# Start-up constant loads split across two DMA queues and semaphores, and the mixer-constant arithmetic on the vector engine moved into the prologue

A Trainium2 kernel in raw Bass, reviewed for correctness before it was run.

## The reference

~~~python
import jax, jax.numpy as jnp
from jax import lax
import numpy as np
D_MODEL = 2048
BATCH = 1
SEQ = 256
DEPTH = 2
MIX_WIDTH = D_MODEL
EPS = 1e-6
LRU_WIDTH = MIX_WIDTH // 2
LRU_BLOCKS = 8
LRU_BLOCK_W = LRU_WIDTH // LRU_BLOCKS
CONV_W = 4
LRU_C = 8.0
MLSTM_WIDTH = MIX_WIDTH // 2
MLSTM_HEADS = 4
MLSTM_DV = MLSTM_WIDTH // MLSTM_HEADS
MLSTM_DK = MLSTM_DV // 2
MLSTM_QK = MLSTM_HEADS * MLSTM_DK
MLSTM_CHUNK = 128
AB_IN = 2 * LRU_WIDTH + 2 * MLSTM_QK + 2 * MLSTM_WIDTH + 2 * MLSTM_HEADS
SB_HEADS = 16
SB_HEAD_DIM = MIX_WIDTH // SB_HEADS
SB_BLOCK = 128
FFN_HIDDEN = ((8 * D_MODEL // 3 + 255) // 256) * 256
kernel_name = "hybrid_rglru_mlstm_stickbreaking_adaln"
def rmsnorm(x, g):
    xf = x.astype(jnp.float32)
    y = xf * lax.rsqrt(jnp.mean(xf * xf, axis=-1, keepdims=True) + EPS)
    return (y * g.astype(jnp.float32)).astype(x.dtype)
def causal_depthwise_conv(x, w, b):
    C = x.shape[-1]
    y = lax.conv_general_dilated(x, w[:, None, :], window_strides=(1,), padding=[(CONV_W - 1, 0)],
                                 dimension_numbers=("NWC", "WIO", "NWC"), feature_group_count=C)
    return y + b
def _linear_recurrence_combine(e1, e2):
    a1, b1 = e1
    a2, b2 = e2
    return a1 * a2, a2 * b1 + b2
def rglru(x, gate_w, gate_b, lam):
    B, S, _ = x.shape
    xb = x.reshape(B, S, LRU_BLOCKS, LRU_BLOCK_W)
    g = jnp.einsum("bsnd,gnde->gbsne", xb, gate_w).reshape(2, B, S, LRU_WIDTH) + gate_b[:, None, None, :]
    r = jax.nn.sigmoid(g[0])
    i = jax.nn.sigmoid(g[1])
    log_a = LRU_C * r * jax.nn.log_sigmoid(lam)
    a = jnp.exp(log_a)
    u = jnp.sqrt(-jnp.expm1(2.0 * log_a)) * (i * x)
    _, h = lax.associative_scan(_linear_recurrence_combine, (a, u), axis=1)
    return h
def mlstm_chunkwise(q, k, v, ig, fg):
    B, S, H, _ = q.shape
    L = MLSTM_CHUNK
    NC = S // L
    def chunks(t):
        t = t.reshape((B, NC, L, H) + t.shape[3:])
        return jnp.moveaxis(jnp.moveaxis(t, 1, 0), 3, 2)
    qc = chunks(q)
    kc = chunks(k * (MLSTM_DK ** -0.5))
    vc = chunks(v)
    lic = chunks(ig)
    lfc = chunks(jax.nn.log_sigmoid(fg))
    causal = jnp.tril(jnp.ones((L, L), dtype=bool))
    def step(carry, xs):
        C, n, m = carry
        qb, kb, vb, li, lf = xs
        bcum = jnp.cumsum(lf, axis=-1)
        Dm = jnp.where(causal, bcum[..., :, None] - bcum[..., None, :] + li[..., None, :], -jnp.inf)
        m_inter = bcum + m[..., None]
        m_t = jnp.maximum(m_inter, jnp.max(Dm, axis=-1))
        w_intra = jnp.exp(Dm - m_t[..., None])
        w_inter = jnp.exp(m_inter - m_t)
        s = jnp.einsum("bhtd,bhsd->bhts", qb, kb) * w_intra
        num = jnp.einsum("bhts,bhsv->bhtv", s, vb) + w_inter[..., None] * jnp.einsum("bhvd,bhtd->bhtv", C, qb)
        den = jnp.sum(s, axis=-1) + w_inter * jnp.einsum("bhd,bhtd->bht", n, qb)
        h = num / jnp.maximum(jnp.abs(den), jnp.exp(-m_t))[..., None]
        b_last = bcum[..., -1]
        gk = b_last[..., None] - bcum + li
        m_new = jnp.maximum(b_last + m, jnp.max(gk, axis=-1))
        decay = jnp.exp(b_last + m - m_new)
        wk = jnp.exp(gk - m_new[..., None])
        C_new = decay[..., None, None] * C + jnp.einsum("bhs,bhsv,bhsd->bhvd", wk, vb, kb)
        n_new = decay[..., None] * n + jnp.einsum("bhs,bhsd->bhd", wk, kb)
        return (C_new, n_new, m_new), h
    init = (jnp.zeros((B, H, MLSTM_DV, MLSTM_DK), jnp.float32),
            jnp.zeros((B, H, MLSTM_DK), jnp.float32),
            jnp.zeros((B, H), jnp.float32))
    _, hs = lax.scan(step, init, (qc, kc, vc, lic, lfc))
    return jnp.transpose(hs, (1, 0, 3, 2, 4)).reshape(B, S, H, MLSTM_DV)
def rglru_mlstm_mixer(h, w_in, w_out, conv_w, conv_b, gate_w, gate_b, lam, m_gate_b, m_norm_g):
    B, S, _ = h.shape
    f32 = jnp.float32
    proj = (h @ w_in).astype(f32)
    cuts = np.cumsum([LRU_WIDTH, LRU_WIDTH, MLSTM_QK, MLSTM_QK, MLSTM_WIDTH, MLSTM_WIDTH, MLSTM_HEADS])
    xa, ya, q, k, v, o, ig, fg = jnp.split(proj, cuts, axis=-1)
    xa = causal_depthwise_conv(xa, conv_w.astype(f32), conv_b.astype(f32))
    out_a = rglru(xa, gate_w.astype(f32), gate_b.astype(f32), lam.astype(f32)) * jax.nn.gelu(ya)
    mgb = m_gate_b.astype(f32)
    hb = mlstm_chunkwise(q.reshape(B, S, MLSTM_HEADS, MLSTM_DK), k.reshape(B, S, MLSTM_HEADS, MLSTM_DK),
                         v.reshape(B, S, MLSTM_HEADS, MLSTM_DV), ig + mgb[0], fg + mgb[1])
    hb = hb * lax.rsqrt(jnp.mean(hb * hb, axis=-1, keepdims=True) + EPS)
    hb = hb * m_norm_g.astype(f32).reshape(MLSTM_HEADS, MLSTM_DV)
    out_b = hb.reshape(B, S, MLSTM_WIDTH) * jax.nn.sigmoid(o)
    mix = jnp.concatenate([out_a, out_b], axis=-1).astype(h.dtype)
    return mix @ w_out
def _stick_breaking_block(qb, kp, vp, start):
    z = jnp.einsum("bhtd,bhsd->bhts", qb, kp) * (SB_HEAD_DIM ** -0.5)
    t_idx = start + jnp.arange(qb.shape[2])
    s_idx = jnp.arange(kp.shape[2])
    mask = s_idx[None, :] < t_idx[:, None]
    log_omb = jnp.where(mask, -jax.nn.softplus(z), 0.0)
    rev = lax.cumsum(log_omb, axis=3, reverse=True)
    log_A = jax.nn.log_sigmoid(z) + (rev - log_omb)
    A = jnp.where(mask, jnp.exp(log_A), 0.0)
    return jnp.einsum("bhts,bhsd->bhtd", A, vp)
def stick_breaking_mixer(h, w_qkv, w_out):
    B, S, _ = h.shape
    qkv = (h @ w_qkv).astype(jnp.float32).reshape(B, S, 3, SB_HEADS, SB_HEAD_DIM)
    qkv = jnp.transpose(qkv, (2, 0, 3, 1, 4))
    q, k, v = qkv[0], qkv[1], qkv[2]
    outs = []
    for start in range(0, S, SB_BLOCK):
        end = start + SB_BLOCK
        outs.append(_stick_breaking_block(q[:, :, start:end], k[:, :, :end], v[:, :, :end], start))
    o = jnp.concatenate(outs, axis=2)
    o = jnp.transpose(o, (0, 2, 1, 3)).reshape(B, S, SB_HEADS * SB_HEAD_DIM).astype(h.dtype)
    return o @ w_out
def swiglu(h, w1, w3, w2):
    return (jax.nn.silu(h @ w1) * (h @ w3)) @ w2
def setup_inputs(seed: int = 0) -> dict:
    key = jax.random.key(seed)
    ks = jax.random.split(key, 24)
    f32 = jnp.float32
    ne, no = (DEPTH + 1) // 2, DEPTH // 2
    def nrm(k, shape, scale):
        return jax.random.normal(k, shape, f32) * scale
    u = jax.random.uniform(ks[13], (ne, LRU_WIDTH), f32, 0.9, 0.999)
    mlstm_gate_b = jnp.stack([nrm(ks[14], (ne, MLSTM_HEADS), 0.1),
                              jax.random.uniform(ks[15], (ne, MLSTM_HEADS), f32, 3.0, 6.0)], axis=1)
    return {
        "x": nrm(ks[0], (BATCH, SEQ, D_MODEL), 1.0),
        "c": nrm(ks[1], (BATCH, D_MODEL), 1.0),
        "ada_w": nrm(ks[2], (DEPTH, 2, D_MODEL, 3 * D_MODEL), 0.5 * D_MODEL ** -0.5),
        "ada_b": nrm(ks[3], (DEPTH, 2, 3 * D_MODEL), 0.02),
        "norm_g": 1.0 + nrm(ks[4], (DEPTH, 2, D_MODEL), 0.02),
        "final_g": 1.0 + nrm(ks[5], (D_MODEL,), 0.02),
        "ffn_w1": nrm(ks[6], (DEPTH, D_MODEL, FFN_HIDDEN), D_MODEL ** -0.5),
        "ffn_w3": nrm(ks[7], (DEPTH, D_MODEL, FFN_HIDDEN), D_MODEL ** -0.5),
        "ffn_w2": nrm(ks[8], (DEPTH, FFN_HIDDEN, D_MODEL), FFN_HIDDEN ** -0.5),
        "ab_w_in": nrm(ks[9], (ne, D_MODEL, AB_IN), D_MODEL ** -0.5),
        "ab_w_out": nrm(ks[10], (ne, MIX_WIDTH, D_MODEL), MIX_WIDTH ** -0.5),
        "lru_conv_w": nrm(ks[11], (ne, CONV_W, LRU_WIDTH), CONV_W ** -0.5),
        "lru_conv_b": nrm(ks[12], (ne, LRU_WIDTH), 0.02),
        "lru_gate_w": nrm(ks[16], (ne, 2, LRU_BLOCKS, LRU_BLOCK_W, LRU_BLOCK_W), LRU_BLOCK_W ** -0.5),
        "lru_gate_b": nrm(ks[17], (ne, 2, LRU_WIDTH), 0.02),
        "lru_lambda": jnp.log(u) - jnp.log1p(-u),
        "mlstm_gate_b": mlstm_gate_b,
        "mlstm_norm_g": 1.0 + nrm(ks[18], (ne, MLSTM_WIDTH), 0.02),
        "sb_w_qkv": nrm(ks[19], (no, D_MODEL, 3 * SB_HEADS * SB_HEAD_DIM), D_MODEL ** -0.5),
        "sb_w_out": nrm(ks[20], (no, SB_HEADS * SB_HEAD_DIM, D_MODEL), (SB_HEADS * SB_HEAD_DIM) ** -0.5),
    }
def reference(x, c, ada_w, ada_b, norm_g, final_g, ffn_w1, ffn_w3, ffn_w2,
              ab_w_in, ab_w_out, lru_conv_w, lru_conv_b, lru_gate_w, lru_gate_b, lru_lambda,
              mlstm_gate_b, mlstm_norm_g, sb_w_qkv, sb_w_out):
    c_act = jax.nn.silu(c)
    for layer in range(DEPTH):
        j = layer // 2
        shift, scale, gate = jnp.split(c_act @ ada_w[layer, 0] + ada_b[layer, 0], 3, axis=-1)
        hn = rmsnorm(x, norm_g[layer, 0]) * (1.0 + scale[:, None, :]) + shift[:, None, :]
        if layer % 2 == 0:
            y = rglru_mlstm_mixer(hn, ab_w_in[j], ab_w_out[j], lru_conv_w[j], lru_conv_b[j],
                                  lru_gate_w[j], lru_gate_b[j], lru_lambda[j],
                                  mlstm_gate_b[j], mlstm_norm_g[j])
        else:
            y = stick_breaking_mixer(hn, sb_w_qkv[j], sb_w_out[j])
        x = x + gate[:, None, :] * y
        shift, scale, gate = jnp.split(c_act @ ada_w[layer, 1] + ada_b[layer, 1], 3, axis=-1)
        hn = rmsnorm(x, norm_g[layer, 1]) * (1.0 + scale[:, None, :]) + shift[:, None, :]
        x = x + gate[:, None, :] * swiglu(hn, ffn_w1[layer], ffn_w3[layer], ffn_w2[layer])
    return rmsnorm(x, final_g)
_drawn_inputs = setup_inputs
def setup_inputs(seed=0):
    import zlib
    import numpy as np
    out = dict(_drawn_inputs(seed))
    spreads = {}
    factors = {'norm_g': 4.498,
     'final_g': 7.544,
     'lru_conv_b': 8.0,
     'lru_gate_b': 8.0,
     'mlstm_norm_g': 27.36}
    for name, (base, spread) in spreads.items():
        noise = np.random.default_rng([zlib.crc32(name.encode()), seed]).standard_normal(out[name].shape)
        drawn = base * np.exp(spread * noise) if base else spread * noise
        out[name] = __import__('jax').numpy.asarray(drawn.astype(out[name].dtype))
    for name, factor in factors.items():
        out[name] = (out[name] * factor).astype(out[name].dtype)
    return out
~~~

## The kernel before

This version passed the check below.

Parts that the change does not touch are left out, as marked.

~~~python
from contextlib import ExitStack
import concourse.bass as bass
from concourse import mybir
ALU = mybir.AluOpType
ACT = mybir.ActivationFunctionType
AX = mybir.AxisListType
F32 = mybir.dt.float32
F32R = mybir.dt.float32r
P = 128
T = 256
D = 2048
KT = D // P
FFN = 5632
FT = FFN // P
EPS = 1e-6
HM = 4
DK = 128
DV = 256
DH = 128
LT = 8
LRU_C = 8.0
GROUPS = [16, 16, 12]
CH = 4
HALF = D // 2
HK = KT // 2
NEVER = -1e30
CREDIT = 4
EARLY = 2 * KT
UP = [2 * n // CH for n in GROUPS]
DOWN = KT // CH
FFN_BODIES = sum(UP) + DOWN * len(GROUPS)
# ... lines 32 to 37 left out
BODIES = FFN1 + FFN_BODIES
LAST_UPDATE = [None, OUT0, FFN0 + FFN_BODIES - DOWN, OUT1, BODIES - DOWN]
UPDATES = {"out0": 0, "down0": KT, "out1": KT * 4, "down1": KT * 5}
STORED = {"x_branch": (0, 4, 0, 4, 1.0), "y_branch": (8, 4, 8, 4, 1.0), "qk": (0, 4, 16, 4, 1.0),
          "o": (8, 4, 24, 4, 1.0), "q": (0, 0, 32, 8, float(DH) ** -0.5), "k": (4, 0, 36, 8, 1.0)}
TOKENS = ("v", "vs")
def run_stream(eng, body, between):
# ... lines 45 to 47 left out
    def ffn(first, layer):
# ... lines 49 to 66 left out
        else:
# ... lines 68 to 71 left out
            bodies(b + UP[2] + 2, DOWN - 2, down + "short", q=2, i0=2)
    between("start", None)
    between("prologue", None)
    between("norm", 0)
    body(IN0, "x_branch", 0, 0, 16, 4, True)
    body(IN0 + 1, "x_branch", 0, 1, 18, 4)
    between("lru", None)
    bodies(IN0 + 2, 2, "y_branch", 20, 4)
    between("gelu", None)
    bodies(IN0 + 4, 2, "qk", 24, 4)
    bodies(IN0 + 6, 2, "v", 28, 4)
    between("gates", None)
    bodies(IN0 + 8, 2, "o", 32, 4)
    between("mlstm", None)
    bodies(OUT0, DOWN, "out0", 36, 2)
    between("norm", 1)
# ... lines 88 to 109 left out
def bass_trunk(nc, xT, c_row, wts, ada, ada_b, norm_g, wgate, conv, lru_w, lru_b, lam, gate_b, mnorm_g, out):
    with ExitStack() as ctx:
        def sb(name, shape, dt=F32):
            return ctx.enter_context(nc.sbuf_tensor(name, shape, dt))
        def sem(name):
            return ctx.enter_context(nc.semaphore(name))
        ps = ctx.enter_context(nc.psum_tensor("ps", [P, 8, 512], F32))
# ... lines 117 to 122 left out
        adaw = sb("adaw", [P, 2, D])
        cact = sb("cact", [P, D])
        work = sb("work", [P, 34, T])
        mod = sb("mod", [P, 12 * KT])
        dots = sb("dots", [P, 4])
        gains = sb("gains", [P, 5, KT])
        slope = sb("slope", [P, KT])
        rstd = sb("rstd", [P, T])
        ones = sb("ones", [P, P])
        minus = sb("minus", [P, P])
        ident = sb("ident", [P, P])
        tri = sb("tri", [P, P])
        shut = sb("shut", [P, 2, P])
        epsb = sb("epsb", [P, 1])
        convw = sb("convw", [P, LT, 5])
        lrub = sb("lrub", [P, 2, LT])
        lamb = sb("lamb", [P, LT])
        lamt = sb("lamt", [P, 4, LT])
        lruc = sb("lruc", [P, 2, LT])
        mng = sb("mng", [P, 8])
        gb = sb("gb", [HM, 2])
        gtok = sb("gtok", [P, 2, 8])
        gcol = sb("gcol", [P, 2, HM])
        weight_loaded = [sem(f"weight_loaded{s}") for s in range(CH)]
        ada_loaded = [sem(f"ada_loaded{s}") for s in range(2)]
        names = """c_loaded x_loaded small_loaded lru_w_loaded stored
            high_ready low_ready halves_multiplied chunks_evicted half_added half_stored
            unit_done mod_added c_ready consts_ready
            square_step variance_ready std_ready rstd_ready slope_ready scaled_ready
            hn_high_ready hn_ready final_ready
            silu_ready hidden_product hidden_high hidden_ready
            gate_w_high gate_w_ready lam_abs lam_exp lam_ready
            conv_ready lru_gates_ready lru_a_ready lru_in_gated lru_root_in lru_roots lru_state gelu_ready
            mixer_low
            gates_summed gate_tokens gate_rows forget_abs forget_exp forget_log
            decay_rows gate_cols gate_cols_read m_scores_raw m_weights m_floor m_scored m_products m_den_abs m_normed
            m_squared m_meansq m_roots m_rstd o_ready m_out m_high
            s_scores s_abs s_exp1 s_log s_softplus s_masked s_logits s_probs
            s_out s_high s_low dve_chain act_chain pool_chain""".split()
        S = {n: sem(n) for n in names}
        XA, XC, GW, W8 = (work[:, i:i + 8, :] for i in (0, 8, 16, 24))
        def flat(ap):
            return ap.rearrange("p a t -> p (a t)")
        def work_tile(i):
            return flat(work[:, bass.ds(i, 1), :])
        vtok = [flat(work[:, 16 + 4 * j:20 + 4 * j, :]) for j in range(2)]
        def m_weight(h):
            return flat(work[:, 24:27, :])[:, (h % 2) * (T + P):(h % 2 + 1) * (T + P)]
        def m_score(h):
            return flat(work[:, 27 + 2 * (h % 2):29 + 2 * (h % 2), :])
# ... lines 173 to 177 left out
        def s_tmp(w):
            return flat(work[:, 22 + 3 * w:25 + 3 * w, :]).rearrange("p (h n) -> p h n", h=2)
        def row(i):
            return work[0:HM, 26 + i, :]
        squares_sum = work[:, 31, :]
        square = work[:, 32, :]
        wg = mid[:, KT - 1, 0, :].rearrange("p (k h g) -> p k h g", k=KT, h=2)
        wg_raw = work[:, 30, 0:8 * KT].rearrange("p (k g) -> p k g", g=8)
        def mod_vec(i, m=slice(0, KT)):
            return mod[:, i * KT:i * KT + KT][:, m]
        def units_count(v):
            return (v + 1) * KT
        def unit_place(u):
            slot = u % 4
            if slot < 2:
                return adaw[:, slot, :], ada_loaded[slot], u // 4
            return raw[:, slot, :], weight_loaded[slot], u // 4
        EARLY_LOADS = EARLY // 4
        def weight_count(n, s):
            return (n + (EARLY_LOADS if s >= 2 else 0)) * 16 + 16
        block = ctx.enter_context(nc.Block())
        @block.sync
        def _(sp):
            sp.dma_start(cact[:, :], c_row.to_broadcast([P, D])).then_inc(S["c_loaded"], 16)
            def body(n, kind, q, i, pair, units, fresh=False):
                for s in range(CH):
                    if units >= 0:
                        sp.wait_ge(S["low_ready"], n * 8 + 2 * s + 2)
                        sp.dma_start(raw[:, s, :], wts[bass.ds(n * CH + s + CH, 1), :, :].rearrange("a p n -> p (a n)"))\
                          .then_inc(weight_loaded[s], 16)
                    for u in range(s * units // CH, (s + 1) * units // CH):
                        sp.wait_ge(S["unit_done"], pair * 2 + u + 1)
                        sp.dma_start(adaw[:, u % 2, :], ada[bass.ds(pair * 2 + u, 1), :, :].rearrange("a p n -> p (a n)"))\
                          .then_inc(ada_loaded[u % 2], 16)
            def between(name, c):
                if name == "prologue":
                    for u in range(EARLY):
                        place, loaded, before = unit_place(u)
                        if before:
                            sp.wait_ge(S["unit_done"], u - 4 + 3)
                        sp.dma_start(place, ada[u, :, :]).then_inc(loaded, 16)
                        if u == 1:
                            sp.dma_start(x[:, :, :], xT).then_inc(S["x_loaded"], 16)
                        if u == 3:
                            for s in range(2):
                                sp.dma_start(raw[:, s, :], wts[s, :, :]).then_inc(weight_loaded[s], 16)
                    for s in range(2, CH):
                        sp.wait_ge(S["unit_done"], EARLY - CH + s + 3)
                        sp.dma_start(raw[:, s, :], wts[s, :, :]).then_inc(weight_loaded[s], 16)
                if name == "norm" and c == 4:
                    for j in range(4):
                        sp.wait_ge(S["final_ready"], 4 * j + 4)
                        sp.dma_start(out[:, 4 * j:4 * j + 4, :], x[:, 4 * j:4 * j + 4, :]).then_inc(S["stored"], 16)
                    sp.wait_ge(S["stored"], 64)
            run_stream(sp, body, between)
        @block.gpsimd
        def _(pool):
# ... lines 235 to 241 left out
            pool.affine_select(out=tri[:, :], in_=minus[:, :], compare_op=ALU.is_ge, fill=0.0, base=0,
                               pattern=[[-1, P]], channel_multiplier=1).then_inc(S["consts_ready"], 1)
            for j, compare in enumerate((ALU.is_gt, ALU.is_ge)):
                pool.affine_select(out=shut[:, j, :], in_=shut[:, j, :], compare_op=compare, fill=0.0, base=0,
                                   pattern=[[-1, P]], channel_multiplier=1).then_inc(S["consts_ready"], 1)
            def squares(norm):
# ... lines 248 to 250 left out
                else:
                    pool.wait_ge(S["x_loaded"], 16)
                pool.memset(squares_sum, 0.0).then_inc(S["square_step"], 1)
                with pool.Fori(0, KT) as m:
# ... lines 255 to 259 left out
                    pool.wait_ge(S["square_step"], m * 2 + 33 * norm + 2)
                    pool.tensor_tensor(squares_sum, squares_sum, square, ALU.add).then_inc(S["square_step"], 1)
            def between(name, c):
                if name == "norm":
# ... lines 264 to 280 left out
        def _(act):
# ... lines 282 to 287 left out
            def body(n, kind, q, i, pair, units, fresh=False):
                for s in range(CH):
                    if units >= 0 or s < 2:
                        split(*split_lead(n, s))
                    if kind in STORED:
                        first, tiles, number, numbers, factor = STORED[kind]
                        act.wait_ge(S["halves_multiplied"], n * 8 + 2 * s + 2 + CREDIT)
                        act.activation(work_tile(i * tiles + (first + s)), ps[:, s, T:2 * T], ACT.Copy, scale=factor)\
                           .then_inc(S["half_stored"], 1)
                    if kind[:2] == "up" and s % 2:
                        act.wait_ge(S["chunks_evicted"], n * CH + s + CREDIT)
                        act.activation(work[:, 2 + s // 2, :], work[:, s // 2, :], ACT.Silu).then_inc(S["silu_ready"], 1)
            def norm(i):
                act.wait_ge(S["variance_ready"], i + 1)
                act.wait_ge(S["consts_ready"], 5)
                if i:
                    act.wait_ge(S["hn_ready"], KT * i)
                act.activation(rstd[:, :], ps[:, 7, 0:T], ACT.Sqrt, scale=1.0 / D, bias=epsb[:, 0:1]).then_inc(S["std_ready"], 1)
                if i < 4:
                    for k in range(KT):
                        act.wait_ge(S["scaled_ready"], KT * i + k + 1)
                        act.activation(hn[:, k, 0, :], work[:, k, :], ACT.Identity, bias=mod_vec(3 * i)[:, k:k + 1])\
                           .then_inc(S["hn_high_ready"], 1)
            def between(name, c):
                if name == "start":
                    for k, (dst, src) in enumerate(((gains[:, :, :], norm_g), (mod[:, :], ada_b), (wg_raw[:, :, :], wgate),
                                                    (convw[:, :, :], conv), (lrub[:, :, :], lru_b), (lamb[:, :], lam),
                                                    (gb[:, :], gate_b), (mng[:, :], mnorm_g))):
                        act.dma_start(dst, src).then_inc(S["small_loaded"], 16)
                    act.dma_start(flat(GW), lru_w).then_inc(S["lru_w_loaded"], 16)
                    act.wait_ge(S["c_loaded"], 16)
                    act.activation(cact[:, :], cact[:, :], ACT.Silu).then_inc(S["c_ready"], 1)
                    act.wait_ge(S["small_loaded"], 16 * 8)
                    act.activation(wg[:, :, 0, :], wg_raw[:, :, :], ACT.Copy).then_inc(S["gate_w_high"], 1)
                    act.wait_ge(S["lam_abs"], 1)
                    act.activation(lamt[:, 1, :], lamt[:, 0, :], ACT.Exp, scale=-1.0).then_inc(S["lam_exp"], 1)
                elif name == "norm" and c:
                    norm(c)
                elif name == "prologue":
                    split(0, 0)
                    split(0, 1)
                    norm(0)
                elif name == "lru":
                    act.wait_ge(S["lam_ready"], 1)
                    for n in range(LT):
                        bank = ps[:, 4 + n % 2, :]
                        act.wait_ge(S["lru_gates_ready"], n + 1)
                        act.activation(W8[:, n, :], bank[:, 0:T], ACT.Tanh, scale=0.5,
                                       bias=lrub[:, 0, n:n + 1]).then_inc(S["act_chain"], 1)
                        act.activation(bank[:, T:2 * T], bank[:, T:2 * T], ACT.Tanh, scale=0.5,
                                       bias=lrub[:, 1, n:n + 1])
                        act.wait_ge(S["act_chain"], 2 * n + 1)
                        act.activation(XA[:, n, :], W8[:, n, :], ACT.Exp, scale=lruc[:, 0, n:n + 1],
                                       bias=lruc[:, 0, n:n + 1]).then_inc(S["act_chain"], 1)
                        act.wait_ge(S["act_chain"], 2 * n + 2)
                        act.activation(W8[:, n, :], W8[:, n, :], ACT.Tanh, scale=lruc[:, 1, n:n + 1],
                                       bias=lruc[:, 1, n:n + 1]).then_inc(S["lru_a_ready"], 1)
                    act.wait_ge(S["lru_root_in"], LT)
                    act.activation(flat(W8), flat(W8), ACT.Sqrt).then_inc(S["lru_roots"], 1)
# ... lines 347 to 401 left out
        def _(dve):
            links = [0]
            def link(ins):
                links[0] += 1
                ins.then_inc(S["dve_chain"], 1)
                dve.wait_ge(S["dve_chain"], links[0])
            def split(n, s):
                for h in range(2):
                    dve.wait_ge(S["high_ready"], n * 8 + 2 * s + h + 1)
                    half = (2 * s + h) % 4
                    dve.tensor_tensor(wlow[:, half, :], raw[:, s, h * HALF:(h + 1) * HALF], whigh[:, half, :].bitcast(F32),
                                      ALU.subtract).then_inc(S["low_ready"], 1)
            def add_unit(place, u, first):
                if u == 0 and first is not None:
                    dve.wait_ge(S["mod_added"], first)
                dve.tensor_tensor_reduce(out=place, in0=place, in1=cact[:, :], scale=1.0, scalar=0.0, op0=ALU.mult,
                                         op1=ALU.add, accum_out=dots[:, u:u + 1]).then_inc(S["unit_done"], 1)
            def add_to_mod(first, units):
                dve.wait_ge(S["unit_done"], first + units + 2)
                columns = mod[:, bass.ds(first, units)]
                dve.tensor_tensor(columns, columns, dots[:, 0:units], ALU.add).then_inc(S["mod_added"], units)
            def units_of(pair, units, s):
                for u in range(s * units // CH, (s + 1) * units // CH):
                    dve.wait_ge(ada_loaded[u % 2], (pair + (u // 2 - EARLY // 2 + EARLY_LOADS)) * 16 + 16)
                    add_unit(adaw[:, u % 2, :], u, pair * 2)
            def halves_sum(s):
                return ps[:, s, :].rearrange("p (h t) -> p t h", h=2)
            def sum_halves(dst, s):
                dve.tensor_reduce(dst, halves_sum(s), AX.X, ALU.add).then_inc(S["chunks_evicted"], 1)
            def update_x(n, s, kind, q, i):
                norm = {"out0": 0, "down0": 1, "out1": 2, "down1": 3}[kind]
                count = q * KT + i * CH + UPDATES[kind] + s
                m = bass.ds(i * CH + s, 1)
                gate = mod[:, bass.ds(i * CH + (s + (3 * norm + 2) * KT), 1)]
                dve.wait_ge(S["mod_added"], units_count(3 * norm + 2))
                tmp = work[:, 8 + s, :]
                xm = x[:, m, :].rearrange("p a t -> p (a t)")
                dve.scalar_tensor_tensor(tmp, ps[:, s, 0:T], gate, xm, ALU.mult, ALU.add).then_inc(S["half_added"], 1)
                dve.wait_ge(S["half_added"], count + 1)
                dve.scalar_tensor_tensor(xm, ps[:, s, T:2 * T], gate, tmp, ALU.mult, ALU.add).then_inc(S["chunks_evicted"], 1)
            def body(n, kind, q, i, pair, units, fresh=False):
                for s in range(CH):
# ... lines 444 to 446 left out
                    if kind in STORED:
                        first, tiles, number, numbers, factor = STORED[kind]
                        dst = work_tile(i * tiles + (first + s))
                        dve.wait_ge(S["half_stored"], i * numbers + (number + s + 1))
                        dve.scalar_tensor_tensor(dst, ps[:, s, 0:T], factor, dst, ALU.mult, ALU.add).then_inc(S["chunks_evicted"], 1)
                    elif kind in TOKENS:
                        if s < 2:
                            dve.wait_ge(S["chunks_evicted"], n * CH + s + CREDIT)
                            dve.sem_inc(S["chunks_evicted"], 1)
                        elif s == 3:
                            for j in range(2):
                                dst = s_vtok[:, j, :] if kind == "vs" else vtok[j][:, bass.ds(i * 512, 512)]
                                dve.tensor_copy(dst, ps[:, 2 + j, :]).then_inc(S["chunks_evicted"], 1)
                    elif kind[:2] == "up":
                        j = s // 2
                        if s % 2 == 0:
                            sum_halves(work[:, j, :], s)
                            units_of(pair, units, s)
                        else:
                            layer = int(kind[2])
                            tile = i * 2 + j
                            count = q * GROUPS[0] + i * 2 + (layer * FT + j)
                            sum_halves(work[:, 4 + j, :], s)
                            units_of(pair, units, s)
                            dve.wait_ge(S["silu_ready"], count + 1)
                            dve.wait_ge(S["chunks_evicted"], n * CH + s + 1 + CREDIT)
                            dve.tensor_tensor(work[:, 6 + j, :], work[:, 2 + j, :], work[:, 4 + j, :], ALU.mult)\
                               .then_inc(S["hidden_product"], 1)
                            dve.wait_ge(S["hidden_product"], count + 1)
                            high = mid[:, bass.ds(tile, 1), 0, :].rearrange("p a t -> p (a t)")
                            low = mid[:, bass.ds(tile, 1), 1, :].rearrange("p a t -> p (a t)")
                            dve.tensor_copy(high, work[:, 6 + j, :]).then_inc(S["hidden_high"], 1)
                            dve.wait_ge(S["hidden_high"], count + 1)
                            dve.tensor_tensor(low, work[:, 6 + j, :], high.bitcast(F32), ALU.subtract).then_inc(S["hidden_ready"], 1)
                    else:
                        update_x(n, s, kind.replace("short", ""), q, i)
                    if kind[:2] != "up":
                        units_of(pair, units, s)
                if units > 0:
                    add_to_mod(pair * 2, units)
            def rstd_of(i):
                dve.wait_ge(S["std_ready"], i + 1)
                dve.reciprocal(rstd[:, :], rstd[:, :]).then_inc(S["rstd_ready"], 1)
                dve.wait_ge(S["rstd_ready"], i + 1)
            def scaled(i, k):
                dve.scalar_tensor_tensor(work[:, k, :], x[:, k, :], slope[:, k:k + 1], rstd[:, :], ALU.mult, ALU.mult)\
                   .then_inc(S["scaled_ready"], 1)
            def low(i, k):
                dve.wait_ge(S["hn_high_ready"], KT * i + k + 1)
                dve.scalar_tensor_tensor(hn[:, k, 1, :], work[:, k, :], mod_vec(3 * i)[:, k:k + 1],
                                         hn[:, k, 0, :].bitcast(F32), ALU.add, ALU.subtract).then_inc(S["hn_ready"], 1)
            def norm(i):
                if i < 4:
                    dve.wait_ge(S["mod_added"], units_count(3 * i + 1))
                    dve.scalar_tensor_tensor(slope[:, :], mod_vec(3 * i + 1), 1.0, gains[:, i, :], ALU.add, ALU.mult)\
                       .then_inc(S["slope_ready"], 1)
                rstd_of(i)
                if i == 4:
                    for k in range(KT):
                        dve.scalar_tensor_tensor(x[:, k, :], x[:, k, :], gains[:, 4, k:k + 1], rstd[:, :],
                                                 ALU.mult, ALU.mult).then_inc(S["final_ready"], 1)
                    return
                dve.wait_ge(S["slope_ready"], i + KT)
                for k in range(KT):
                    scaled(i, k)
                    if k:
                        low(i, k - 1)
                low(i, KT - 1)
            def between(name, c):
                if name == "start":
                    dve.sem_inc(S["unit_done"], 2)
                    dve.sem_inc(S["chunks_evicted"], CREDIT)
                    dve.sem_inc(S["s_low"], 2)
                    dve.wait_ge(S["small_loaded"], 16 * 8)
                    dve.scalar_tensor_tensor(lamt[:, 0, :], lamb[:, :], -1.0, lamb[:, :], ALU.mult, ALU.max).then_inc(S["lam_abs"], 1)
                    dve.wait_ge(S["gate_w_high"], 1)
                    dve.tensor_tensor(wg[:, :, 1, :], wg_raw[:, :, :], wg[:, :, 0, :].bitcast(F32), ALU.subtract)\
                       .then_inc(S["gate_w_ready"], 1)
                    dve.tensor_scalar(lrub[:, :, :], lrub[:, :, :], 0.5, None, ALU.mult)
                    dve.tensor_scalar(mng[:, :], mng[:, :], 0.5, None, ALU.mult)
                    dve.wait_ge(S["lam_exp"], 1)
                    e, t, s, s2 = lamt[:, 1, :], lamt[:, 2, :], lamt[:, 0, :], lamt[:, 3, :]
                    link(dve.tensor_scalar(t, e, 2.0, None, ALU.add))
                    link(dve.reciprocal(t, t))
                    link(dve.tensor_tensor(s, e, t, ALU.mult))
                    link(dve.tensor_tensor(s2, s, s, ALU.mult))
                    link(dve.tensor_scalar(t, s2, 1.0 / 15, None, ALU.mult))
                    for k in (13, 11, 9, 7, 5, 3):
                        link(dve.scalar_tensor_tensor(t, t, 1.0 / k, s2, ALU.add, ALU.mult))
                    link(dve.scalar_tensor_tensor(t, t, 1.0, s, ALU.add, ALU.mult))
                    link(dve.tensor_scalar(s2, lamb[:, :], 0.0, None, ALU.min))
                    link(dve.scalar_tensor_tensor(t, t, -2.0, s2, ALU.mult, ALU.add))
                    dve.tensor_scalar(lruc[:, 0, :], t, LRU_C / 2, None, ALU.mult)
                    dve.tensor_scalar(lruc[:, 1, :], t, -LRU_C / 2, None, ALU.mult).then_inc(S["lam_ready"], 1)
                    dve.wait_ge(S["c_ready"], 1)
                elif name == "prologue":
                    normed = 0
                    for k in range(KT):
                        if k == 3:
                            split(0, 0)
                            split(0, 1)
                        for u in (2 * k, 2 * k + 1):
                            place, loaded, before = unit_place(u)
                            dve.wait_ge(loaded, before * 16 + 16)
                            add_unit(place, u % 4, u or None)
                        columns = mod[:, k:k + KT + 1:KT]
                        dve.wait_ge(S["unit_done"], 2 * k + 2 + 2)
                        dve.tensor_tensor(columns, columns, dots[:, u % 4 - 1:u % 4 + 1], ALU.add).then_inc(S["mod_added"], 2)
                        dve.wait_ge(S["mod_added"], 2 * k + 2)
                        dve.scalar_tensor_tensor(slope[:, k:k + 1], mod_vec(1)[:, k:k + 1], 1.0, gains[:, 0, k:k + 1],
                                                 ALU.add, ALU.mult).then_inc(S["slope_ready"], 1)
                        if k == 7:
                            rstd_of(0)
                        for _ in range(2 if k >= 7 else 0):
                            if normed <= k:
                                dve.wait_ge(S["slope_ready"], normed + 1)
                                scaled(0, normed)
                                if normed:
                                    low(0, normed - 1)
                                normed += 1
                    low(0, KT - 1)
                elif name == "norm" and c:
                    norm(c)
                elif name == "lru":
                    dve.wait_ge(S["chunks_evicted"], (IN0 + 2) * CH + CREDIT)
                    for n in range(LT):
                        link(dve.tensor_scalar(XC[:, n, :], XA[:, n, :], convw[:, n, 3:4], convw[:, n, 4:5], ALU.mult, ALU.add))
                        for back in (1, 2, 3):
                            ins = dve.scalar_tensor_tensor(XC[:, n, back:T], XA[:, n, 0:T - back], convw[:, n, 3 - back:4 - back],
                                                           XC[:, n, back:T], ALU.mult, ALU.add)
                            if back < 3:
                                link(ins)
                        ins.then_inc(S["conv_ready"], 1)
                    for n in range(LT):
                        bank = ps[:, 4 + n % 2, :]
                        dve.wait_ge(S["lru_a_ready"], n + 1)
                        dve.wait_ge(S["conv_ready"], LT)
                        dve.scalar_tensor_tensor(XC[:, n, :], bank[:, T:2 * T], 1.0, XC[:, n, :], ALU.add, ALU.mult)\
                           .then_inc(S["lru_in_gated"], 1)
                        link(dve.tensor_tensor(bank[:, 0:T], XA[:, n, :], XA[:, n, :], ALU.mult))
                        dve.scalar_tensor_tensor(W8[:, n, :], bank[:, 0:T], 1.0, W8[:, n, :], ALU.add, ALU.mult)\
                           .then_inc(S["lru_root_in"], 1)
                    dve.wait_ge(S["lru_roots"], 1)
                    dve.wait_ge(S["lru_in_gated"], LT)
                    link(dve.scalar_tensor_tensor(flat(XC), flat(W8), 0.5, flat(XC), ALU.mult, ALU.mult))
                    for n in range(LT):
                        dve.tensor_tensor_scan(W8[:, n, :], XA[:, n, :], XC[:, n, :], 0.0, ALU.mult, ALU.add)\
                           .then_inc(S["lru_state"], 1)
                    dve.wait_ge(S["lru_state"], LT)
                elif name == "gelu":
                    dve.wait_ge(S["gelu_ready"], 1)
                    link(dve.tensor_tensor(flat(W8), flat(W8), flat(XC), ALU.mult))
                    link(dve.tensor_copy(mid[:, 0:8, 0, :], W8[:, :, :]))
                    dve.tensor_tensor(mid[:, 0:8, 1, :], W8[:, :, :], mid[:, 0:8, 0, :].bitcast(F32), ALU.subtract)\
                       .then_inc(S["mixer_low"], 1)
                    dve.wait_ge(S["mixer_low"], 1)
                elif name == "gates":
                    dve.wait_ge(S["gates_summed"], 1)
                    for j in range(2):
                        ins = dve.tensor_reduce(gtok[:, j, :], ps[:, 5, 16 * j:16 * j + 16].rearrange("p (h t) -> p t h", h=2),
                                                AX.X, ALU.add)
                    ins.then_inc(S["gate_tokens"], 1)
                    dve.wait_ge(S["gate_rows"], 1)
                    dve.tensor_scalar(row(3), ps[0:HM, 4, 0:T], gb[:, 0:1], None, ALU.add)
                    dve.memset(row(4), 0.0)
                    link(dve.tensor_scalar(row(0), ps[0:HM, 4, T:2 * T], gb[:, 1:2], None, ALU.add))
                    dve.scalar_tensor_tensor(row(1), row(0), -1.0, row(0), ALU.mult, ALU.max).then_inc(S["forget_abs"], 1)
                    link(dve.tensor_scalar(row(0), row(0), 0.0, None, ALU.min))
                    dve.wait_ge(S["forget_log"], 1)
                    link(dve.tensor_tensor(row(0), row(0), row(2), ALU.subtract))
                    dve.wait_ge(S["consts_ready"], 5)
                    link(dve.tensor_tensor_scan(row(2), row(0), row(4), 0.0, ALU.add, ALU.add))
                    link(dve.tensor_tensor(row(5), row(3), row(2), ALU.subtract))
                    link(dve.tensor_tensor_scan(row(1), row(5), row(5), 0.0, ALU.max, ALU.max))
                    dve.tensor_scalar(row(6), row(1), -1.0, None, ALU.mult)
                    dve.scalar_tensor_tensor(row(7), row(2), -1.0, row(1), ALU.mult, ALU.subtract)\
                       .then_inc(S["decay_rows"], 1)
                    dve.wait_ge(S["gate_cols"], 1)
                    dve.tensor_copy(gcol[:, :, :], ps[:, 6, 0:2 * HM].rearrange("p (a h) -> p a h", a=2)).then_inc(S["gate_cols_read"], 1)
                elif name == "mlstm":
# ... lines 627 to 632 left out
                    def normed(h):
                        f = m_floor_row(h)
                        dve.wait_ge(S["m_den_abs"], h + 1)
                        link(dve.tensor_tensor(f, ps[:, 2, (h % 2) * T:(h % 2) * T + T], f, ALU.max))
                        link(dve.reciprocal(f, f))
                        dve.tensor_tensor(work[:, h:h + 5:4, :], ps[:, h % 2, :].rearrange("p (a t) -> p a t", a=2),
                                          f.rearrange("p (a t) -> p a t", a=1).to_broadcast([P, 2, T]), ALU.mult)\
                           .then_inc(S["m_normed"], 1)
                    scored(0)
                    for h in range(1, HM):
                        scored(h) if h == 1 else None
                        normed(h - 1)
                        if h + 1 < HM:
# ... lines 646 to 649 left out
                    for v in range(2):
                        o = XC[:, v:8:2, :]
                        ins = dve.scalar_tensor_tensor(o, o, 1.0, work[:, 4 * v:4 * v + 4, :], ALU.add, ALU.mult)
                    link(ins)
                    dve.wait_ge(S["m_roots"], 1)
                    link(dve.reciprocal(flat(work[:, 24:28, :]), flat(work[:, 24:28, :])))
                    for j in range(8):
                        dve.scalar_tensor_tensor(XC[:, j, :], XC[:, j, :], mng[:, j:j + 1], work[:, 24 + j // 2, :],
                                                 ALU.mult, ALU.mult).then_inc(S["m_out"], 1)
                    dve.wait_ge(S["m_high"], 1)
                    dve.tensor_tensor(mid[:, 8:16, 1, :], XC[:, :, :], mid[:, 8:16, 0, :].bitcast(F32), ALU.subtract)\
                       .then_inc(S["mixer_low"], 1)
                elif name == "scores":
                    for w in range(2):
                        z = ps[:, 4 + 2 * w:6 + 2 * w, 0:T + P]
                        dve.wait_ge(S["s_log"], c * 2 + w + 1)
                        dve.scalar_tensor_tensor(s_soft(w), z, 0.0, s_tmp(w), ALU.max, ALU.add).then_inc(S["s_softplus"], 1)
                elif name == "values":
                    for w in range(2):
                        dve.wait_ge(S["s_high"], c * 2 + w + 1)
                        m = mid[:, bass.ds(c * 4 + 2 * w, 2), :, :]
                        dve.tensor_tensor(m[:, :, 1, :], ps[:, 4 + 2 * w, :].rearrange("p (h t) -> p h t", h=2),
                                          m[:, :, 0, :].bitcast(F32), ALU.subtract).then_inc(S["s_low"], 1)
            run_stream(dve, body, between)
        @block.tensor
        def _(pe):
# ... lines 676 to 733 left out
            def between(name, c):
# ... lines 735 to 739 left out
                elif name == "lru":
                    pe.wait_ge(S["lru_w_loaded"], 16)
                    gw = flat(GW).rearrange("p (g n e) -> p g n e", g=2, n=LT)
                    for n in range(LT):
# ... lines 744 to 749 left out
                elif name == "gates":
                    pe.wait_ge(S["gate_w_ready"], 1)
                    pe.wait_ge(S["lru_root_in"], LT)
                    for j in range(2):
# ... lines 754 to 770 left out
                elif name == "mlstm":
# ... lines 772 to 775 left out
                    def scores(h):
# ... lines 777 to 787 left out
                        pe.matmul(ps[:, 6, T:T + P], k[:, P:T], q[:, P:T], start=True, stop=True).then_inc(S["m_scores_raw"], 1)
                    def causal(dst, lhs, score):
                        pe.matmul(dst, lhs[0], score[:, 0:T], start=True, stop=False, skip_group_check=True)
                        return pe.matmul(dst[:, P:T], lhs[1], score[:, T:T + P], start=False, stop=True, skip_group_check=True)
# ... lines 792 to 855 left out
def kernel(x, c, ada_w, ada_b, norm_g, final_g, ffn_w1, ffn_w3, ffn_w2, ab_w_in, ab_w_out, lru_conv_w, lru_conv_b,
# ... lines 857 to 912 left out
    args = {name: nc.dram_tensor(name + "_dram", a.shape, mybir.dt.from_np(a.dtype), kind="ExternalInput").ap()
            for name, a in data.items()}
    out = nc.dram_tensor("out_dram", (P, KT, T), F32, kind="ExternalOutput").ap()
# ... lines 916 to 919 left out
~~~

## The change

The first adaLN units need only `cact`, `mod` and `gains`, so `mod` and `gains` now load from the SP queue under their own semaphore `norm_consts_loaded`. The six mixer constants stay on the ACT queue under `small_loaded`, issued after the Silu of `cact`. The vector work that prepares the gate-weight low half and the RG-LRU decay constants becomes `mixer_constants()` and runs at `k == 3` of the prologue. The vector engine can then start on the modulation dot products sooner, without waiting for the mixer's small tensors and the log-sigmoid series.

~~~diff
--- before.py
+++ after.py
@@ -144,9 +144,9 @@
         gtok = sb("gtok", [P, 2, 8])
         gcol = sb("gcol", [P, 2, HM])
         weight_loaded = [sem(f"weight_loaded{s}") for s in range(CH)]
         ada_loaded = [sem(f"ada_loaded{s}") for s in range(2)]
-        names = """c_loaded x_loaded small_loaded lru_w_loaded stored
+        names = """c_loaded norm_consts_loaded x_loaded small_loaded lru_w_loaded stored
             high_ready low_ready halves_multiplied chunks_evicted half_added half_stored
             unit_done mod_added c_ready consts_ready
             square_step variance_ready std_ready rstd_ready slope_ready scaled_ready
             hn_high_ready hn_ready final_ready
@@ -198,8 +198,10 @@
         block = ctx.enter_context(nc.Block())
         @block.sync
         def _(sp):
             sp.dma_start(cact[:, :], c_row.to_broadcast([P, D])).then_inc(S["c_loaded"], 16)
+            sp.dma_start(mod[:, :], ada_b).then_inc(S["norm_consts_loaded"], 16)
+            sp.dma_start(gains[:, :, :], norm_g).then_inc(S["norm_consts_loaded"], 16)
             def body(n, kind, q, i, pair, units, fresh=False):
                 for s in range(CH):
                     if units >= 0:
                         sp.wait_ge(S["low_ready"], n * 8 + 2 * s + 2)
@@ -309,16 +311,15 @@
                         act.activation(hn[:, k, 0, :], work[:, k, :], ACT.Identity, bias=mod_vec(3 * i)[:, k:k + 1])\
                            .then_inc(S["hn_high_ready"], 1)
             def between(name, c):
                 if name == "start":
-                    for k, (dst, src) in enumerate(((gains[:, :, :], norm_g), (mod[:, :], ada_b), (wg_raw[:, :, :], wgate),
-                                                    (convw[:, :, :], conv), (lrub[:, :, :], lru_b), (lamb[:, :], lam),
-                                                    (gb[:, :], gate_b), (mng[:, :], mnorm_g))):
+                    act.wait_ge(S["c_loaded"], 16)
+                    act.activation(cact[:, :], cact[:, :], ACT.Silu).then_inc(S["c_ready"], 1)
+                    for dst, src in ((wg_raw[:, :, :], wgate), (convw[:, :, :], conv), (lrub[:, :, :], lru_b), (lamb[:, :], lam),
+                                     (gb[:, :], gate_b), (mng[:, :], mnorm_g)):
                         act.dma_start(dst, src).then_inc(S["small_loaded"], 16)
                     act.dma_start(flat(GW), lru_w).then_inc(S["lru_w_loaded"], 16)
-                    act.wait_ge(S["c_loaded"], 16)
-                    act.activation(cact[:, :], cact[:, :], ACT.Silu).then_inc(S["c_ready"], 1)
-                    act.wait_ge(S["small_loaded"], 16 * 8)
+                    act.wait_ge(S["small_loaded"], 16 * 6)
                     act.activation(wg[:, :, 0, :], wg_raw[:, :, :], ACT.Copy).then_inc(S["gate_w_high"], 1)
                     act.wait_ge(S["lam_abs"], 1)
                     act.activation(lamt[:, 1, :], lamt[:, 0, :], ACT.Exp, scale=-1.0).then_inc(S["lam_exp"], 1)
                 elif name == "norm" and c:
@@ -483,8 +484,30 @@
                     if kind[:2] != "up":
                         units_of(pair, units, s)
                 if units > 0:
                     add_to_mod(pair * 2, units)
+            def mixer_constants():
+                dve.wait_ge(S["small_loaded"], 16 * 6)
+                dve.scalar_tensor_tensor(lamt[:, 0, :], lamb[:, :], -1.0, lamb[:, :], ALU.mult, ALU.max).then_inc(S["lam_abs"], 1)
+                dve.wait_ge(S["gate_w_high"], 1)
+                dve.tensor_tensor(wg[:, :, 1, :], wg_raw[:, :, :], wg[:, :, 0, :].bitcast(F32), ALU.subtract)\
+                   .then_inc(S["gate_w_ready"], 1)
+                dve.tensor_scalar(lrub[:, :, :], lrub[:, :, :], 0.5, None, ALU.mult)
+                dve.tensor_scalar(mng[:, :], mng[:, :], 0.5, None, ALU.mult)
+                dve.wait_ge(S["lam_exp"], 1)
+                e, t, s, s2 = lamt[:, 1, :], lamt[:, 2, :], lamt[:, 0, :], lamt[:, 3, :]
+                link(dve.tensor_scalar(t, e, 2.0, None, ALU.add))
+                link(dve.reciprocal(t, t))
+                link(dve.tensor_tensor(s, e, t, ALU.mult))
+                link(dve.tensor_tensor(s2, s, s, ALU.mult))
+                link(dve.tensor_scalar(t, s2, 1.0 / 15, None, ALU.mult))
+                for k in (13, 11, 9, 7, 5, 3):
+                    link(dve.scalar_tensor_tensor(t, t, 1.0 / k, s2, ALU.add, ALU.mult))
+                link(dve.scalar_tensor_tensor(t, t, 1.0, s, ALU.add, ALU.mult))
+                link(dve.tensor_scalar(s2, lamb[:, :], 0.0, None, ALU.min))
+                link(dve.scalar_tensor_tensor(t, t, -2.0, s2, ALU.mult, ALU.add))
+                dve.tensor_scalar(lruc[:, 0, :], t, LRU_C / 2, None, ALU.mult)
+                dve.tensor_scalar(lruc[:, 1, :], t, -LRU_C / 2, None, ALU.mult).then_inc(S["lam_ready"], 1)
             def rstd_of(i):
                 dve.wait_ge(S["std_ready"], i + 1)
                 dve.reciprocal(rstd[:, :], rstd[:, :]).then_inc(S["rstd_ready"], 1)
                 dve.wait_ge(S["rstd_ready"], i + 1)
@@ -516,34 +539,15 @@
                 if name == "start":
                     dve.sem_inc(S["unit_done"], 2)
                     dve.sem_inc(S["chunks_evicted"], CREDIT)
                     dve.sem_inc(S["s_low"], 2)
-                    dve.wait_ge(S["small_loaded"], 16 * 8)
-                    dve.scalar_tensor_tensor(lamt[:, 0, :], lamb[:, :], -1.0, lamb[:, :], ALU.mult, ALU.max).then_inc(S["lam_abs"], 1)
-                    dve.wait_ge(S["gate_w_high"], 1)
-                    dve.tensor_tensor(wg[:, :, 1, :], wg_raw[:, :, :], wg[:, :, 0, :].bitcast(F32), ALU.subtract)\
-                       .then_inc(S["gate_w_ready"], 1)
-                    dve.tensor_scalar(lrub[:, :, :], lrub[:, :, :], 0.5, None, ALU.mult)
-                    dve.tensor_scalar(mng[:, :], mng[:, :], 0.5, None, ALU.mult)
-                    dve.wait_ge(S["lam_exp"], 1)
-                    e, t, s, s2 = lamt[:, 1, :], lamt[:, 2, :], lamt[:, 0, :], lamt[:, 3, :]
-                    link(dve.tensor_scalar(t, e, 2.0, None, ALU.add))
-                    link(dve.reciprocal(t, t))
-                    link(dve.tensor_tensor(s, e, t, ALU.mult))
-                    link(dve.tensor_tensor(s2, s, s, ALU.mult))
-                    link(dve.tensor_scalar(t, s2, 1.0 / 15, None, ALU.mult))
-                    for k in (13, 11, 9, 7, 5, 3):
-                        link(dve.scalar_tensor_tensor(t, t, 1.0 / k, s2, ALU.add, ALU.mult))
-                    link(dve.scalar_tensor_tensor(t, t, 1.0, s, ALU.add, ALU.mult))
-                    link(dve.tensor_scalar(s2, lamb[:, :], 0.0, None, ALU.min))
-                    link(dve.scalar_tensor_tensor(t, t, -2.0, s2, ALU.mult, ALU.add))
-                    dve.tensor_scalar(lruc[:, 0, :], t, LRU_C / 2, None, ALU.mult)
-                    dve.tensor_scalar(lruc[:, 1, :], t, -LRU_C / 2, None, ALU.mult).then_inc(S["lam_ready"], 1)
+                    dve.wait_ge(S["norm_consts_loaded"], 32)
                     dve.wait_ge(S["c_ready"], 1)
                 elif name == "prologue":
                     normed = 0
                     for k in range(KT):
                         if k == 3:
+                            mixer_constants()
                             split(0, 0)
                             split(0, 1)
                         for u in (2 * k, 2 * k + 1):
                             place, loaded, before = unit_place(u)
~~~

## The check

The check is the build for the chip, then a run in the instruction-level simulator with its race detector on. The run must end, and the outputs must be finite and agree with the reference within bounds. The ways it can end:

A. it passes
B. a data race: two accesses to the same memory (SBUF, PSUM or DRAM) that nothing orders, a PSUM bank conflict among them
C. a semaphore race: a wait that different increments can meet, or an increment or clear that is not ordered with a wait and can change what the wait sees
D. deadlock or hang: instructions wait on each other for ever, whether the build finds the cycle, the simulator stops, or the run times out
E. NaN or inf turns up in an output or on the way
F. wrong values: finite, but they differ from the reference by more than the check allows
G. a read of memory that was never written or still holds another tile's data, or an access out of bounds
H. the build refuses the kernel: no space, an operand or instruction that the hardware rules do not allow, or a check of the builder such as low-precision accumulation
I. the chip stops the program with an error

## The review, before the run

**Deadlock, the main risk.** ACT now stops inside "start" at `act.wait_ge(S["lam_abs"], 1)` until DVE reaches `k == 3` of the prologue. The question is whether DVE needs ACT any earlier than that.
- For k = 0, 1, 2, DVE consumes units 0 to 5. It waits on the load semaphores from SP, on its own `unit_done` and `mod_added`, and once on `c_ready`.
- ACT raises `c_ready` before it issues its own DMAs, so before the stop.
- SP loads units 0 to 3 freely. For u = 4 it waits for `unit_done >= 3`, which is the initial 2 plus unit 0. For u = 5 it waits for 4. Neither needs ACT.
- In `mixer_constants()` the handshake runs as follows: ACT raises `gate_w_high` after `small_loaded`, DVE raises `lam_abs`, ACT raises `lam_exp`, and DVE continues. ACT raises `gate_w_high` before it waits for `lam_abs`, so there is no cycle.
- DVE's `split(0, 0)` follows and needs `high_ready`. ACT issues that in its prologue, after `lam_exp`. The raw slots 0 and 1 were requested at u == 3.
- `std_ready` is first needed at `k == 7`, well after ACT has been released.

**Semaphore counts.**
- `small_loaded` receives six DMAs of 16, which is 96. Both visible waits are `16 * 6`.
- `norm_consts_loaded` receives two DMAs, which is 32, and DVE waits for 32. Each wait is for the full total, so a partial completion of one DMA cannot stand in for another.
- A wait for 128 on `small_loaded` in an omitted section would hang. None is visible, and the consumers of these tensors that are shown do not need one.
- `dve_chain` expectations come from the Python counter `links[0]`. The moved links are still the first ones emitted, since nothing shown in "start" or in k = 0..2 links. The numbers therefore still match program order.

**`mod` and `gains`.** SP's DMAs write them, and DVE waits for 32 before its first `columns` add or `slope` operation. ACT no longer waits on their load directly. It reads `mod_vec(0)` as a bias only after `scaled_ready`, which DVE raises after waiting for `mod_added` on that column. That column was rewritten by DVE after the DMA, so the order is transitive. The final gain is read by DVE too.

**`wg_raw` (`work[:, 30]`) lives longer.** During the prologue `scaled` writes work tiles 0 to 15, `lru_w` lands in 16 to 23, and the pool uses 31 and 32. The first x-branch bodies store into tiles 0 to 7. Tile 30 is next written as part of `W8` in "lru", behind `lam_ready`, which follows DVE's read of `wg_raw`. Safe.

**`wg` in `mid[:, 15, 0]`.** ACT writes the high part and DVE the low part after `gate_w_high`. PE waits for `gate_w_ready` in "gates". No other visible prologue code writes `mid`.

**`lrub`, `lruc`, `mng`, `gb`, `convw`.** ACT reads `lrub` and `lruc` after `lam_ready`, which is attached to the last instruction of the function, as before. The DVE readers run later in program order than its `small_loaded` wait.

**`lamt`.** DVE overwrites row 0 as `s` only after `lam_exp`, so ACT's read of it has finished. Each dependent step is linked as before.

**`cact`.** The in-place Silu still waits for `c_loaded`, and DVE still waits for `c_ready`.

**Python scope.** `mixer_constants` has its own `k`, `s` and `t`, so the prologue's `k` and `u` are not disturbed. It uses `link`, which is defined above it. It is called once.

**Build.** One semaphore is added to roughly a hundred, and the Trainium skill's overview gives 256 per core. The two moved DMAs keep their shapes and dtypes and are plain copies from SP.

**Numerics.** The operations and operands are the same, and only their time changes.

The place that deserves the least trust is the ACT stop on `lam_abs` in "start" against DVE's arrival at `k == 3`. The trace above closes it. What remains is a wait in the omitted lines.

Chances: A 93%, B 2%, C 1%, D 2%, E 0.5%, F 0.5%, G 0.5%, H 0.4%, I 0.1%.

Forecast: A

## The result

The version passed the check.

## An earlier try

An earlier version of this change deadlocked:

~~~text
DeadlockException: Deadlock detected!
simulate(): machine quiescent with 19 timeline(s) still parked — deadlock:
  core 0 I-1807: parked on SemWait { wait: SyncWait { sync_type: semaphore, id: 115, ant_name: Some("chunks_evicted"), wait_mode: sem_ge_imm, wait_value: Some(45), wait_reg: None }, receive_overhead_ns: 35 }
  core 0 I-1809: parked on DeviceAcquire { device: Engine { engine: Pool, component: WAIT_STAGE }, role: OTHER, parts: DeviceParts { mask: 65535, mode: 0 } }
  core 0 I-1975: parked on SemWait { wait: SyncWait { sync_type: semaphore, id: 137, ant_name: Some("lam_abs"), wait_mode: sem_ge_imm, wait_value: Some(1), wait_reg: None }, receive_overhead_ns: 8 }
  core 0 I-1977: parked on DeviceAcquire { device: Engine { engine: Activation, component: WAIT_STAGE }, role: OTHER, parts: DeviceParts { mask: 65535, mode: 0 } }
  core 0 I-4071: parked on SemWait { wait: SyncWait { sync_type: semaphore, id: 112, ant_name: Some("high_ready"), wait_mode: sem_ge_imm, wait_value: Some(1), wait_reg: None }, receive_overhead_ns: 7 }
  core 0 I-4073: parked on DeviceAcquire { device: Engine { engine: DVE, component: WAIT_STAGE }, role: OTHER, parts: DeviceParts { mask: 65535, mode: 0 } }
[cut]
~~~

From that version to this one:

~~~diff
--- before.py
+++ after.py
@@ -540,21 +540,21 @@
                     dve.sem_inc(S["unit_done"], 2)
                     dve.sem_inc(S["chunks_evicted"], CREDIT)
                     dve.sem_inc(S["s_low"], 2)
                     dve.wait_ge(S["norm_consts_loaded"], 32)
                     dve.wait_ge(S["c_ready"], 1)
                 elif name == "prologue":
                     normed = 0
                     for k in range(KT):
                         if k == 3:
+                            mixer_constants()
                             split(0, 0)
                             split(0, 1)
-                            mixer_constants()
                         for u in (2 * k, 2 * k + 1):
                             place, loaded, before = unit_place(u)
                             dve.wait_ge(loaded, before * 16 + 16)
                             add_unit(place, u % 4, u or None)
                         columns = mod[:, k:k + KT + 1:KT]
                         dve.wait_ge(S["unit_done"], 2 * k + 2 + 2)
                         dve.tensor_tensor(columns, columns, dots[:, u % 4 - 1:u % 4 + 1], ALU.add).then_inc(S["mod_added"], 2)
                         dve.wait_ge(S["mod_added"], 2 * k + 2)
                         dve.scalar_tensor_tensor(slope[:, k:k + 1], mod_vec(1)[:, k:k + 1], 1.0, gains[:, 0, k:k + 1],
~~~

## Which parts matter

Each of these was run through the same check:

- the change without its part at lines 313 to 320 (from `for k, (dst, src) in enumerate(((gains[:, :, :], norm_g), (mod[:, :], `) of the kernel before: failed with a data race ("RaceCondition: Single-core race (core 0) / WRITE(mod) without proper synchronization with prior op WRITE(mod) that updates norm_consts_loaded to 16, but this WRITE only waited on norm_consts_loaded >= 0. Both are SDMA packets (numbered per (queue, engine) ring, over the whole run, in the order their producers registered them): prior is packets on HWDGE queue of SP (qSPDynamicHW) engines 0,1,2,3,4,5,6,7,8,9,10,11,12,13,14,15 (#1 on engine 0); current is packets on HWDGE queue of Activation (qActDynamicHW) engines 0,1,2,3,4,5,6,7,8,9,10,11,12,13,14,15 (#1 ")
- the change without its part at lines 520 to 540 (from `dve.wait_ge(S["small_loaded"], 16 * 8)`) of the kernel before: deadlocked ("DeadlockException: Deadlock detected! / simulate(): machine quiescent with 19 timeline(s) still parked — deadlock: /   core 0 I-1807: parked on SemWait { wait: SyncWait { sync_type: semaphore, id: 115, ant_name: Some("chunks_evicted"), wait_mode: sem_ge_imm, wait_value: Some(45), wait_reg: None }, receive_overhead_ns: 35 }")

## Why

**Order of the two handshakes (the riskiest place).** `run_stream` calls `between("start", None)` and then `between("prologue", None)` on whichever engine it is given.

On ACT, `act.wait_ge(S["lam_abs"], 1)` stands in "start". Its `split(0, 0)`, which raises `high_ready`, comes after it, in "prologue". On DVE at `k == 3`, `mixer_constants()` stands first and `split(0, 0)` second. DVE therefore raises `lam_abs` before it waits for `high_ready`. ACT passes `lam_abs`, raises `lam_exp`, and moves on to its split.

Inside `mixer_constants()`, DVE also waits for `gate_w_high`. ACT raises that just before its own `lam_abs` wait, so there is no cycle there either.

The earlier try had the opposite DVE order: `split(0, 0)`, `split(0, 1)`, then `mixer_constants()`. DVE reached the `high_ready` wait with `lam_abs` still ahead of it, while ACT sat at `lam_abs` with its split still ahead. The tool lists both waits as parked, each for value 1. Moving one line up is the only difference from the passing version. The parked `chunks_evicted` wait for 45 fits a later consumer that both engines starve.

**What DVE needs before `k == 3`.** In trips 0 to 2, DVE consumes units 0 to 5. It waits there for load semaphores raised by SP's DMAs and for its own counters, and before them, in "start", for `norm_consts_loaded` and `c_ready`. ACT raises `c_ready` before the `lam_abs` wait, so parking ACT there does not starve those trips.

**Count on `small_loaded`.** ACT now issues six loads on it, 6 × 16 = 96, and both waits shown are `16 * 6`. In the run without the part at lines 520 to 540, DVE keeps `dve.wait_ge(S["small_loaded"], 16 * 8)`, which is 128 and can never be met. That run deadlocked. Its printed excerpt names only `chunks_evicted`, so placing the hang at the 128 wait rests on this count.

**One load of `mod`.** SP loads `mod` and `gains`, and ACT no longer does. In the run without the part at lines 313 to 320, ACT's old list stayed. The detector reported two unordered DMA writes of `mod`, one on the SP queue and one on the Activation queue. The new loads therefore had to replace the old ones.

**First use of `mod` and `gains`.** DVE waits with `dve.wait_ge(S["norm_consts_loaded"], 32)` before the prologue. The Trainium skill, "DMA: Bandwidth & Descriptors", says only a full count shows that all data landed. The value 32 is the full count of two loads sharing one semaphore, and a wait for 16 would not cover both (not run). ACT's bias read of `mod_vec(0)` has no load wait of its own. It follows `scaled_ready`, which DVE raises after waiting for `mod_added` on that column.

**`dve_chain`.** The numbers come from the Python counter in `link`. It advances as each instruction is emitted, so the counts keep the order in which the instructions are issued.

**Not settled.** No run isolates the earlier Silu, a wait below 32, or a call placed at another trip before the split.

## On a chip

All runs shown are simulator runs, so a chip run remains open, including the gain in start-up time that the change aims at. From the code, the new ordering rests on counted semaphores, full DMA totals and the order of each engine's queue rather than on arrival times. How closely the Silu, Exp and Sqrt tables match the reference on silicon is not shown here.

## The review in hindsight

The forecast of A was right. The deciding step was the trace of ACT's stop against DVE's arrival at `k == 3`, with the sentence "DVE's `split(0, 0)` follows and needs `high_ready`. ACT issues that in its prologue, after `lam_exp`." That is the dependency the earlier try closed into a cycle by placing the splits first.

The check of trips 0 to 2 was also needed. It showed that DVE can reach `k == 3` with ACT parked, because `c_ready` comes before the stop.

The count of 96 against `16 * 6` matches what the run without lines 520 to 540 suggests, since a leftover 128 could not be met. On `mod`, the review traced the readers after the load. It did not state that the removal of ACT's old load is what prevents two DMAs from writing the same bytes, which the other left-out run shows. This is a small omission and does not affect the verdict.

It named the `lam_abs` stop as the place of least trust, and the earlier try confirms that choice.

## What to carry to other kernels

When a block with a two-way handshake between engines is moved, list both engines' waits and increments in code order. Check that every increment the partner needs to reach its later work stands before the first wait that depends on that work; here swapping that block with two calls decided between deadlock and pass. When loads move to another queue and semaphore, delete the old loads, change each wait on the old semaphore to its new total, and check that every reader of the moved data is ordered after the full count of the new one: here one leftover gave a write race, and the other ended in a deadlock that the counts explain.
